# A change to a kernel

A Trainium2 kernel in raw Bass. Each change is traced through the code before it is run; then its result is given, and at the end why.

## The inputs

From the reference program:

~~~python
D_MODEL = 2048
BATCH = 1
SEQ = 512
DEPTH = 2
DEC_BATCH = 8
DEC_SEQ = 1
PAST_LEN = 4096
PAGE_SIZE = 128
HEAD_DIM = 128
H_HG = 4
H_ML = 6
H_RT = 6
W_HG = H_HG * HEAD_DIM
W_ML = H_ML * HEAD_DIM
W_RT = H_RT * HEAD_DIM
D_MIX = W_HG + W_ML + W_RT
CONV_W = 4
HG_CHUNK = 16
CHUNK = 64
ROPE_BASE = 10000.0
EPS = 1e-6
COL_SIZES = (W_HG, W_HG, W_HG,
             W_ML, W_ML, W_ML, H_ML, H_ML,
             W_RT, W_RT, W_RT,
             D_MIX)
N_IN = sum(COL_SIZES)
kernel_name = 'hymba_hgrn2_mlstm_retnet_step'
_drawn_inputs = setup_inputs
def setup_inputs(seed: int = 0) -> dict:
    key = jax.random.key(seed)
    ks = jax.random.split(key, 24)
    def nrm(k, shape, s):
        return s * jax.random.normal(k, shape, dtype=jnp.float32)
    return {
        'x_prompt': nrm(ks[0], (BATCH, SEQ, D_MODEL), 1.0),
        'x_sample': nrm(ks[1], (DEC_BATCH, DEC_SEQ, D_MODEL), 1.0),
        'state_hgrn': nrm(ks[2], (DEPTH, DEC_BATCH, H_HG, HEAD_DIM, HEAD_DIM), 0.5),
        'state_mlstm_C': nrm(ks[3], (DEPTH, DEC_BATCH, H_ML, HEAD_DIM, HEAD_DIM), 0.5),
        'state_mlstm_n': nrm(ks[4], (DEPTH, DEC_BATCH, H_ML, HEAD_DIM), 0.5),
        'state_mlstm_m': nrm(ks[5], (DEPTH, DEC_BATCH, H_ML), 1.0),
        'state_mlstm_conv': nrm(ks[6], (DEPTH, DEC_BATCH, CONV_W - 1, 2 * W_ML), 1.0),
        'state_ret': nrm(ks[7], (DEPTH, DEC_BATCH, H_RT, HEAD_DIM, HEAD_DIM), 0.5),
        'c_prompt': nrm(ks[8], (BATCH, D_MODEL), 1.0),
        'c_sample': nrm(ks[9], (DEC_BATCH, D_MODEL), 1.0),
        'g_norm': 1.0 + nrm(ks[10], (DEPTH, D_MODEL), 0.02),
        'w_ada': nrm(ks[11], (DEPTH, D_MODEL, 3 * D_MODEL), 0.5 * D_MODEL ** -0.5),
        'b_ada': nrm(ks[12], (DEPTH, 3 * D_MODEL), 0.02),
        'w_in': nrm(ks[13], (DEPTH, D_MODEL, N_IN), D_MODEL ** -0.5),
        'hgrn_lb': nrm(ks[14], (DEPTH, W_HG), 1.0),
        'mlstm_conv_w': nrm(ks[15], (DEPTH, CONV_W, 2 * W_ML), CONV_W ** -0.5),
        'mlstm_conv_b': nrm(ks[16], (DEPTH, 2 * W_ML), 0.02),
        'mlstm_b_i': nrm(ks[17], (DEPTH, H_ML), 0.1),
        'mlstm_b_f': jnp.linspace(3.0, 6.0, H_ML, dtype=jnp.float32)[None, :] + nrm(ks[18], (DEPTH, H_ML), 0.1),
        'mlstm_skip': 1.0 + nrm(ks[19], (DEPTH, W_ML), 0.02),
        'w_gn': 1.0 + nrm(ks[20], (DEPTH, D_MIX), 0.02),
        'w_out': nrm(ks[21], (DEPTH, D_MIX, D_MODEL), D_MIX ** -0.5),
        'g_final': 1.0 + nrm(ks[22], (D_MODEL,), 0.02),
    }
def setup_inputs(seed=0):
    import zlib
    import numpy as np
    out = dict(_drawn_inputs(seed))
    spreads = {}
    factors = {'mlstm_skip': 8.0, 'w_gn': 8.0, 'g_final': 2.826}
    for name, (base, spread) in spreads.items():
        noise = np.random.default_rng([zlib.crc32(name.encode()), seed]).standard_normal(out[name].shape)
        drawn = base * np.exp(spread * noise) if base else spread * noise
        out[name] = __import__('jax').numpy.asarray(drawn.astype(out[name].dtype))
    for name, factor in factors.items():
        out[name] = (out[name] * factor).astype(out[name].dtype)
    return out
~~~

## The kernel

This version passes the check below. Parts that the changes do not touch are left out, as marked.

~~~python
from contextlib import ExitStack
import numpy as np
import concourse.bass as bass
from concourse import mybir
F32 = mybir.dt.float32
F32R = mybir.dt.float32r
U8 = mybir.dt.uint8
ALU = mybir.AluOpType
ACT = mybir.ActivationFunctionType
P = 128
DEPTH, D, T, NS, HD = 2, 2048, 512, 8, 128
KB = D // P
TOK = T + NS
HALF = TOK // 2
QUART = TOK // 4
CH = 128
NC = T // CH
H_HG, H_ML, H_RT = 4, 6, 6
NH = H_HG + H_ML + H_RT
W_HG, W_ML, W_RT = H_HG * HD, H_ML * HD, H_RT * HD
COL_HG = (W_HG, 0, 2 * W_HG)
COL_ML = (3 * W_HG, 3 * W_HG + W_ML, 3 * W_HG + 2 * W_ML)
COL_GATES = 3 * W_HG + 3 * W_ML
COL_RT = tuple(COL_GATES + 2 * H_ML + j * W_RT for j in range(3))
COL_Z = COL_GATES + 2 * H_ML + 3 * W_RT
CONV_W = 4
PAD = CONV_W - 1
# ... lines 28 to 30 left out
LEVELS = 7
ADA_N = 512
ADA_GROUPS = 2 * D // ADA_N
ADA_K = 2
ADA_PIECES = KB // ADA_K
ADA_SLOTS = 5
# ... lines 37 to 42 stand in the diff
LOW_FIRST = 4
TILES = 4 * NH + KB
# ... lines 45 to 52 left out
C_ONE = C_SUM + 9
C_PAIR = C_ONE + 128
N_CST = C_PAIR + 2
HC_D, HC_IN, HC_ST, HC_CD, HC_G = 0, 128, 640, 641, 645
N_HC = 653
GR = 98
KINDS = ["rt"] + ["hg"] * H_HG + ["ml"] * H_ML + ["rt"] * (H_RT - 1)
FIRST_ML = KINDS.index("ml")
BASE = {"hg": 0, "ml": H_HG, "rt": H_HG + H_ML}
COUNT = {"hg": H_HG, "ml": H_ML, "rt": H_RT}
COLS = {"hg": COL_HG, "ml": COL_ML, "rt": COL_RT}
# ... lines 64 to 101 left out
def program(nc, x_prompt, x_sample, st_hg, st_c, st_n, st_m, st_conv, st_rt, c_prompt, c_sample, g_norm,
# ... lines 103 to 105 left out
    with ExitStack() as ctx:
        def sb(name, *shape, dt=F32):
            return ctx.enter_context(nc.sbuf_tensor(name, list(shape), dt))
        def sem(name):
            return ctx.enter_context(nc.semaphore(name))
        pj = ctx.enter_context(nc.psum_tensor("pj", [P, 4, 512], F32))
        mx = ctx.enter_context(nc.psum_tensor("mx", [P, 4, 512], F32))
        cst = sb("cst", P, N_CST)
        lmask = sb("lmask", P, LEVELS * 128, dt=U8)
        with nc.sbuf_tensor("rows", [P, 2 * KB * TOK], F32) as rows_t:
            pass
        hh = sb("hh", P, KB, TOK, dt=F32R)
        hl = sb("hl", P, KB, TOK, dt=F32R)
        o = sb("o", P, KB, TOK)
        raw = sb("raw", P, RAW, KB * P // 2)
        with nc.sbuf_tensor("weight_pieces", [P, 4 * KB * P], F32) as pieces_t:
            pass
        whi = sb("whi", P, 2, KB * P, dt=F32R)
        wlo = sb("wlo", P, 2, KB * P, dt=F32R)
        xv = sb("xv", P, 2 * (PAD + TOK) + 3 * TOK)
        x0, x1 = xv[:, 0:PAD + TOK], xv[:, PAD + TOK:2 * (PAD + TOK)]
        v, q, k = (xv[:, 2 * PAD + m * TOK:2 * PAD + (m + 1) * TOK] for m in (2, 3, 4))
        t1, t2, t3, t4 = (sb(n, P, TOK) for n in ("t1", "t2", "t3", "t4"))
        with nc.sbuf_tensor("whi_third", [P, LEVELS * T], F32R) as third_t:
            pass
        whi_third = third_t[:, T * 2 + 384:T * 2 + 384 + KB * P]
        lev = sb("lev", P, LEVELS, T)
        qd, dt = sb("qd", P, T), sb("dt", P, T)
        z, zw = sb("z", P, TOK), sb("zw", P, TOK)
        a = t1[:, 0:T].rearrange("p (c t) -> p c t", c=NC)
        kt = t2[:, 0:T].rearrange("p (c t) -> p c t", c=NC)
# ... lines 137 to 142 stand in the diff
        big = lev[:, 4:6, :].rearrange("p a b -> p (a b)")
        r6, iw6 = (o[0:H_ML, n, 0:T] for n in (4, 5))
        levf = lev[:].rearrange("p a b -> p (a b)")
# ... lines 146 to 158 stand in the diff
        rstd = sb("rstd", P, NC + 1)
        prm = sb("prm", P, N_PRM)
# ... lines 161 to 167 left out
        sct = sb("sct", P, KB, 32)
        mod = sb("mod", P, 3 * KB, 9)
        ag = sb("ag", P, KB, 9)
# ... lines 171 to 174 left out
        eps = gb[:, 1:2]
# ... lines 176 to 187 left out
        ones = cst[:, C_ONE:C_ONE + 128]
        pair = cst[0:GR, C_PAIR:C_PAIR + 2]
        ssum = cst[:, C_SUM:C_SUM + 9]
# ... lines 191 to 198 stand in the diff
        ada_used = sem("ada_used")
        adb_in = [sem(f"adb_in{j}") for j in range(ADA_SLOTS)]
        raw_in = [sem(f"raw_in{j}") for j in range(2)]
        hi_done, lo_done = sem("hi_done"), sem("lo_done")
        tile_done = sem("tile_done")
# ... lines 204 to 208 left out
        xt_ready, xt_taken = sem("xt_ready"), sem("xt_taken")
        silu_log, silu_sig, silu_exp = sem("silu_log"), sem("silu_sig"), sem("silu_exp")
        sct_made, sct_ready, sct_taken = sem("sct_made"), sem("sct_ready"), sem("sct_taken")
        init_done, lb_diff, lb_ln = sem("init_done"), sem("lb_diff"), sem("lb_ln")
        lb_log, lb_exp = sem("lb_log"), sem("lb_exp")
        prm_tr, prm_taken = sem("prm_tr"), sem("prm_taken")
        ada_taken, ada_sum = sem("ada_taken"), sem("ada_sum")
        rs_made = sem("rs_made")
        sq_acc, sq_sum = sem("sq_acc"), sem("sq_sum")
        h_hi, hn_ready, h_ready, hs_ready = sem("h_hi"), sem("hn_ready"), sem("h_ready"), sem("hs_ready")
        taken = sem("taken")
# ... lines 220 to 227 left out
        gsem = {n: sem("g_" + n) for n in ("proj", "both", "rows", "a1", "v1", "a2", "tr", "col", "v2")}
# ... lines 229 to 234 left out
        xrow = rows_t[:, 0:4 * D].rearrange("p (b d) -> p b d", b=4)
        half_h = KB * TOK // 2
# ... lines 237 to 244 stand in the diff
        FIN_BANKS = (mx[:, 0], mx[:, 1], pj[:, 0], pj[:, 1], mx[:, 2], pj[:, 2], pj[:, 3])
# ... lines 246 to 267 left out
        def ada_slot(piece):
            s = piece % ADA_SLOTS
            first = 2 * ADA_N * s if s < 3 else (2 * (PAD + TOK) if s == 3 else 0)
            at = (levf if s < 3 else xv)[:, first:first + 2 * ADA_N]
# ... lines 272 to 277 stand in the diff
            return 3 * (h - FIRST_ML) + x
        def head_of(l, h):
            kind = KINDS[h]
# ... lines 281 to 290 left out
        def high_of(t):
            return whi_third if t % TILES == 2 else whi[:, t % 2, :]
        def ht(g, j):
            return g * 4 + j + 3
        block = ctx.enter_context(nc.Block())
        @block.sync
        def _(e):
            def load(t, par, src):
                e.wait_ge(lo_done, t - 1)
                for b in range(2):
                    e.dma_start(raw[:, 2 * par + b, :].rearrange("p (k n) -> p k n", k=KB // 2),
                                src[:, b * KB // 2:(b + 1) * KB // 2, :]).then_inc(raw_in[par], 16)
# ... lines 303 to 320 left out
            def first_piece(p):
                at = piece_at[piece_slot[p]]
                earlier = [x for x in range(p) if piece_slot[x] == piece_slot[p]]
                if earlier:
# ... lines 325 to 338 stand in the diff
            e.dma_start(srow, x_sample.rearrange("b t d -> (b t) d")).then_inc(x_in, 16)
            e.dma_start(xrow, x_prompt[0].rearrange("(b p) d -> p b d", p=P)).then_inc(x_in, 16)
            for p in range(FIRST_PIECES):
                first_piece(p)
                if p == 5:
# ... lines 344 to 352 stand in the diff
                if l:
                    e.wait_ge(gsem["v2"], l)
                e.dma_start(gw[:], wi[:, :, COL_GATES:COL_GATES + 2 * H_ML]).then_inc(gates_in, 16)
# ... lines 356 to 358 left out
                e.dma_start(conv_s[l, :, 0:PAD - 1, :], st_conv[l, :, 1:PAD, :]).then_inc(stored, 16)
                state = {"hg": (st_hg, hg_s), "ml": (st_c, c_s), "rt": (st_rt, rt_s)}
                def fetch(h):
                    kind, i, n, g, _t = head_of(l, h)
                    e.wait_ge(stored, 16 * stores_before(g - 1 if h else g))
                    e.wait_ge(head_done, g)
                    e.dma_start(ss2[:, g % 2], state[kind][0][l, :, i].rearrange("b k v -> k b v")).then_inc(state_in[g % 2], 16)
                    if kind == "ml":
                        if n:
                            e.wait_ge(as_["cvc"], n)
                        for j in range(2):
                            cs = slice(i * HD + j * W_ML, (i + 1) * HD + j * W_ML)
                            e.dma_start(cvr[:, j, :], st_conv[l, :, :, cs].rearrange("b r d -> (b r) d")).then_inc(hist_in, 16)
                        for s in range(2):
                            e.dma_start(nr2[s:GR:32, g % 2, :], st_n[l, s::2, i, :]).then_inc(nrow_in[g % 2], 16)
                    if kind == "rt":
                        e.dma_start(hc2[:, g % 2, :], hc_d[i]).then_inc(hc_in[g % 2], 16)
                def store(h):
# ... lines 377 to 382 left out
                    if kind == "ml":
                        e.wait_ge(as_["cvo"], n + 1)
                        for j in range(2):
                            cs = slice(i * HD + j * W_ML, (i + 1) * HD + j * W_ML)
                            e.dma_start(conv_p[l, 0, :, cs], cvo[0:PAD, j, :]).then_inc(stored, 16)
                            e.dma_start(conv_s[l, :, PAD - 1, cs], cvo[PAD:PAD + NS, j, :]).then_inc(stored, 16)
                    e.wait_ge(vs["ss"], g + 1)
                    e.dma_start(state[kind][1][l, :, i].rearrange("b k v -> k b v"), ss2[:, g % 2]).then_inc(stored, 16)
                    if kind == "ml":
                        e.wait_ge(vs["nrow"], n + 1)
                        for s in range(2):
                            e.dma_start(n_s[l, s::2, i, :], nr2[s:GR:32, g % 2, :]).then_inc(stored, 16)
# ... lines 395 to 398 left out
                    else:
# ... lines 400 to 415 stand in the diff
                            e.dma_start(rows_kept[l, 0:H_ML, :], r6).then_inc(rows_saved, 16)
# ... lines 417 to 420 left out
                        e.dma_start(iw, rows_kept[l, H_ML + i, :].partition_broadcast(P)).then_inc(rows_in, 16)
# ... lines 422 to 429 stand in the diff
                    def gate_load(x):
# ... lines 431 to 433 left out
                        if session == 0:
                            e.wait_ge(prm_taken, 2 * (l + 1))
                            e.wait_ge(head_done, l * NH + FIRST_ML + 1)
                        e.wait_ge(gate_used, l * SESSIONS + session)
                        block, k = divmod(session, 8)
# ... lines 439 to 520 left out
        @block.gpsimd
# ... lines 522 to 533 stand in the diff
                e.tensor_tensor(hl[:, kb, :], o[:, kb, :], hh[:, kb, :].bitcast(F32), ALU.subtract).then_inc(o_lo, 1)
# ... lines 535 to 548 left out
        def _(e):
            def quarter(par, part, ready=None, parts=4):
                for kb in range(KB // parts * part, KB // parts * (part + 1)):
                    if ready is not None:
                        ready(kb)
                    for b in range(2):
                        for m, (w, x) in enumerate(((whi, hh), (wlo, hh), (whi, hl))):
                            last = e.matmul(pj[:, 2 * par + b, 0:HALF], w[:, par, kb * P:(kb + 1) * P],
                                            x[:, kb, b * HALF:(b + 1) * HALF],
                                            start=(kb == 0 and m == 0), stop=(kb == KB - 1 and m == 2))
                return last
            def tr(out, src, n):
                return e.transpose(out, src, cst[0:n, C_ID:C_ID + n])
# ... lines 562 to 573 left out
            for kb in range(KB):
                if kb >= 4:
                    e.wait_ge(xt_taken, kb - 3)
                for b in range(4):
                    last = tr(pj[:, kb % 4, b * P:(b + 1) * P], xrow[:, b, kb * P:(kb + 1) * P], P)
                last.then_inc(xt_ready, 1)
# ... lines 580 to 591 stand in the diff
                t0 = l * TILES
                def params():
                    e.wait_ge(prm_in, 128)
                    tr(mx[:, 1, 0:N_PRM], prow[0:N_PRM, :], N_PRM)
                    tr(mx[:, 1, 128:128 + N_BIAS], brow[0:N_BIAS, :], N_BIAS).then_inc(prm_tr, 1)
                def params_next():
                    e.wait_ge(prm_in, (l + 2) * 128)
# ... lines 599 to 631 stand in the diff
                    if session >= SESSIONS:
# ... lines 633 to 646 left out
                def ada_pair(pair):
# ... lines 648 to 652 left out
                    for piece in (2 * pair, 2 * pair + 1):
                        e.wait_ge(adb_in[piece % ADA_SLOTS], 16 * (piece // ADA_SLOTS + 1))
                        for j in range(ADA_K):
                            kb = ADA_K * (piece % ADA_PIECES) + j
                            r = 32 * (kb % 4)
                            last = e.matmul(mx[r:r + 32, n % 2, :], sct[:, kb, :], ada_slot(piece)[:, j, :],
                                            start=(kb < 4), stop=(kb >= KB - 4))
                        last.then_inc(ada_used, 1)
# ... lines 661 to 676 stand in the diff
                def tile(t, j, g, hooks):
                    tile_wait(t + j, j, g)
                    for part in range(8):
                        last = quarter(j % 2, part, parts=8)
                        if part == 7:
                            last.then_inc(tile_done, 1)
                        elif part % 2 and j == 3 and g % NH == NH - 1:
                            last.then_inc(z_quarter, 1)
                        for hook in hooks.get(part, ()):
                            hook()
                def third(t, g):
                    e.wait_ge(hi_done, t + 1)
                    for m, (w, x) in enumerate(((whi_third, hh), (whi_third, hl), (wlo[:, 0, :], hh))):
                        if m == 2:
                            e.wait_ge(lo_done, t + 1)
                        for kb in range(KB):
                            for b in range(2):
# ... lines 694 to 712 stand in the diff
                    for kb in range(KB):
                        for m, x in enumerate((hh, hl)):
# ... lines 715 to 720 left out
                    e.wait_ge(gsem["both"], l + 1)
# ... lines 722 to 724 left out
                    last.then_inc(gsem["rows"], 1)
# ... lines 726 to 736 left out
                             start=True, stop=True).then_inc(gsem["tr"], 1)
                def hooks_of(h):
# ... lines 739 to 842 left out
                        def back():
# ... lines 844 to 848 left out
                            tr(mx[:, 3, 0:GR], hos[0:GR, :], GR).then_inc(ps["back"], 1)
                        def ml_conv():
                            e.wait_ge(taken, ht(g, 1))
# ... lines 852 to 854 left out
                        if kind == "hg":
                            own = ({}, {2: (level_scores((-1, 0)),),
                                        **{lv + 2: (level_scores((lv,)),) for lv in range(1, 6)}},
                                   {0: (level_scores((6,)),), 2: (rows,), 5: (states_u,), 7: (outputs,)})
# ... lines 859 to 864 stand in the diff
                    own, late = hooks_of(h)
                    if h == 1:
                        own[0][1] = (gate_rows_project,)
                        own[0][4] = (forget_rows,)
                        own[1][2] = (lambda: e.wait_ge(gsem["a1"], l + 1),) + own[1][2]
                    if h == FIRST_ML - 1:
                        own[0][3] = (gate_columns,)
                        own[1][2] = (lambda: e.wait_ge(gsem["col"], l + 1),) + own[1][2]
# ... lines 873 to 882 stand in the diff
                    if part == 0:
                        e.wait_ge(lo_done, t0 + 4 * NH + n + 1)
                        if n >= 2:
                            e.wait_ge(out_added, l * KB + n - 1)
                        else:
                            e.wait_ge(taken, (l + 1) * NH * 4 + n + 1)
                    last = quarter(n % 2, part, (lambda kb: o_ready(e, l, kb)) if n == 0 else None)
                    if part == 3:
                        last.then_inc(tile_done, 1)
# ... lines 892 to 974 left out
        def _(e):
            def act(out, in_, func, **kw):
                return e.activation(out, in_, func, **kw)
# ... lines 978 to 990 left out
            act(o[:, :, T:TOK], mx[:, 3, 0:NS * KB].rearrange("p (k s) -> p k s", s=NS), ACT.Copy).then_inc(sct_taken, 1)
            for kb in range(KB):
                e.wait_ge(xt_ready, kb + 1)
                act(o[:, kb, 0:T], pj[:, kb % 4, :], ACT.Copy).then_inc(xt_taken, 1)
            def high(t, half, par, used=True):
                e.wait_ge(raw_in[par], half * 32)
                if used:
                    e.wait_ge(tile_done, t - 1)
                act(high_of(t), raw[:, 2 * par:2 * par + 2, :].rearrange("p a b -> p (a b)"), ACT.Copy).then_inc(hi_done, 1)
            def high_o(l, kb):
                act(hh[:, kb, :], o[:, kb, :], ACT.Copy).then_inc(o_hi, 1)
# ... lines 1002 to 1019 stand in the diff
                    e.wait_ge(ada_sum, before + n - 1)
# ... lines 1021 to 1032 stand in the diff
                        high(l * TILES + j, l * TILES // 2 + 1, j)
                    norm(l)
                    ada_take(ADA_GROUPS - 1, (qd, dt), mx, 0)
# ... lines 1036 to 1044 stand in the diff
                    act(lbc[:, 2, :], lbc[:, 2, :], ACT.Exp, scale=-1.0)
                    e.drain()
                    act(lbc[:, 2, :], lbc[:, 2, :], ACT.Ln, bias=1.0).then_inc(lb_ln, 1)
                    e.wait_ge(lb_log, 1)
                    act(lbv[:], lbc[:, 0:2, :], ACT.Exp).then_inc(lb_exp, 1)
                def gate_logs():
                    e.wait_ge(gsem["proj"], l + 1)
                    e.wait_ge(y_saved, (l + 1) * 16)
                    for j in range(4):
                        last = act(g_both[:, j * QUART:(j + 1) * QUART], mx[32 * j:32 * j + 2 * H_ML, 0, 0:QUART], ACT.Identity,
                                   bias=gb[0:2 * H_ML, 0:1])
                    last.then_inc(gsem["both"], 1)
                    e.wait_ge(gsem["rows"], l + 1)
# ... lines 1058 to 1072 left out
                def head(h):
                        kind, i, n, g, t0 = head_of(l, h)
                        hc = hc2[:, g % 2]
                        def take(j, dst, off, scale=1.0, swapped=None):
                            t = t0 + j
                            src = (mx[:, 0], mx[:, 1]) if (h, j) == (0, 2) else (pj[:, 2 * (j % 2)], pj[:, 2 * (j % 2) + 1])
                            e.wait_ge(tile_done, t + 1)
                            for b in range(2):
                                cs = slice(b * HALF, (b + 1) * HALF)
                                last = act(dst[:, off + b * HALF:off + (b + 1) * HALF], src[b][:, 0:HALF],
                                           ACT.Copy, scale=scale)
                                if swapped is not None:
                                    act(swapped[0:64, cs], src[b][64:128, 0:HALF], ACT.Copy, scale=scale)
                                    last = act(swapped[64:128, cs], src[b][0:64, 0:HALF], ACT.Copy, scale=scale)
# ... lines 1087 to 1094 stand in the diff
                            if g:
                                e.wait_ge(ps["tr"], g)
                            e.wait_ge(taken, ht(g, 2))
# ... lines 1098 to 1213 left out
        def _(e):
            def tt(out, a_, b_, op):
                return e.tensor_tensor(out, a_, b_, op)
            def ts(out, a_, s1, s2, op0, op1=None):
                return e.tensor_scalar(out, a_, s1, s2, op0, op1) if op1 is not None else e.tensor_scalar(out, a_, s1, None, op0)
            def stt(out, a_, s, b_, op0, op1):
                return e.scalar_tensor_tensor(out=out, in0=a_, scalar=s, in1=b_, op0=op0, op1=op1)
# ... lines 1221 to 1252 left out
            e.wait_ge(sct_taken, 1)
            for kb in range(KB):
                e.wait_ge(xt_taken, kb + 1)
                square(kb, kb < KB - 1)
                if kb >= KB - 2:
                    e.sem_inc(sq_acc, 1)
# ... lines 1259 to 1270 stand in the diff
                    e.wait_ge(ada_sum, ADA_GROUPS - 1)
                    e.wait_ge(prm_taken, 4)
                    tt(mod[:, 0:2 * KB - 4, :], adds[:, 0:2 * KB - 4], bias2[:, 0:2 * KB - 4], A_)
# ... lines 1274 to 1277 left out
                if l:
                    tt(hs_all[:, 0:KB - 4], o[:, 0:KB - 4, T:TOK], ag[:, 0:KB - 4, 1:9], M)
                    e.drain()
                    e.wait_ge(rs_made, l + 1)
# ... lines 1282 to 1298 stand in the diff
                        tt(mod[:, 2 * KB - 4:2 * KB, :], mx[:, 1, 9 * (2 * KB - 4):18 * KB].rearrange("p (k s) -> p k s", s=9), bias2[:, 2 * KB - 4:2 * KB], A_)
                        e.drain()
                        stt(ag[:, KB - 4:KB], mod[:, 2 * KB - 4:2 * KB, :], 1.0, prm2[:, KB - 4:KB], A_, M)
                        e.drain()
# ... lines 1303 to 1309 stand in the diff
                    e.drain()
                    e.tensor_copy(hh[:, ks, T:TOK], hs)
# ... lines 1312 to 1325 stand in the diff
                    e.memset(lbc[:, 1, :], 0.0)
# ... lines 1327 to 1377 left out
                    e.wait_ge(gsem["tr"], l + 1)
# ... lines 1379 to 1733 left out
~~~

## The check

Each version is built for the chip and then run in the instruction-level simulator with its race detector on. The run must end, and the outputs must be finite and agree with the reference within bounds. A version can fail by a data race, a semaphore race, a deadlock, NaN or inf, wrong values, a read of memory that it has not written, or a refusal by the build. The simulator fills memory that was never written with NaN and refuses most reads of bytes that still belong to an earlier tile.

## Change 1, to the kernel above

~~~diff
--- before.py
+++ after.py
@@ -37,6 +37,7 @@
 ADA_PAIRS = ADA_GROUPS * ADA_PIECES // 2
 ADA_LATE = 2
 FIRST_PIECES = 32
+FIRST_BLOCKS = ((0, 8), (8, 4), (12, 4))
 SESSIONS = 32
 RAW = 4
 LOW_CUT = 4
@@ -137,6 +138,8 @@
         vt = v[:, 0:NC * (HD + 1)].rearrange("p (c t) -> p c t", c=NC)
         ho = k[:, 0:T].rearrange("p (c t) -> p c t", c=NC)
         st = sb("st", P, NC, HD + 1)
+        with nc.sbuf_tensor("wlo_third", [P, KB * P], F32R) as wlo_third:
+            pass
         ss2 = sb("ss", P, 2, NS, HD)
         apart = sb("apart", P, 3, 4 * 32)
         ct = sb("ct", P, HD)
@@ -146,13 +149,15 @@
         q_pairs = levf[:, 0:2 * HD]
         rope_t = levf[:, 2 * HD:2 * HD + 2 * TOK]
         iw = levf[:, 2 * HD + 2 * TOK:2 * HD + 2 * TOK + T]
+        with nc.sbuf_tensor("spare_piece", [P, D], F32) as spare_t:
+            pass
         hc2 = sb("hc", P, 2, N_HC)
         cvr = sb("cvr", NS * PAD, 2, HD)
         cvc = sb("cvc", P, 2, NS * PAD)
         cvo = sb("cvo", PAD + NS, 2, HD)
-        nr2 = sb("nr", P, 2, HD)
         sr = sb("sr", P, 3, HD)
         sw = sb("sw", P, HD)
+        nr2 = sb("nr", P, 2, HD)
         sm = sb("sm", P, 64)
         bst = sb("bst", P, NC + 1, 6)
         bag = sb("bag", P, NC + 1, 2)
@@ -191,8 +196,8 @@
         spare = sem("spare")
         lm_taken, const_in, x_in, prm_in, gates_in = sem("lm_taken"), sem("const_in"), sem("x_in"), sem("prm_in"), sem("gates_in")
         c_in, lm_in = sem("c_in"), sem("lm_in")
-        piece_in = [sem(f"piece_in{j}") for j in range(12)]
-        piece_used, block_taken, block_tr = sem("piece_used"), sem("block_taken"), sem("block_tr")
+        piece_in = [sem(f"piece_in{j}") for j in range(14)]
+        piece_used, block_taken, block_tr, mod_made = sem("piece_used"), sem("block_taken"), sem("block_tr"), sem("mod_made")
         gate_in = [sem(f"gate_in{j}") for j in range(2)]
         rows_saved, rows_in = sem("rows_saved"), sem("rows_in")
         gate_used, gate_added, gate_tr, gate_ready = sem("gate_used"), sem("gate_added"), sem("gate_tr"), sem("gate_ready")
@@ -237,8 +242,9 @@
         crow, srow = rows_t[0:9, 2 * half_h:2 * half_h + D], rows_t[0:NS, 2 * half_h + D:2 * half_h + 2 * D]
         piece_at = [raw[:, 2 * j:2 * j + 2, :].rearrange("p a b -> p (a b)") for j in range(2)]
         piece_at += [pieces_t[:, j * D:(j + 1) * D] for j in range(4)]
-        piece_at += [rows_t[:, x:x + D] for x in (0, D, half_h, half_h + D, 3 * half_h, 3 * half_h + D)]
-        piece_slot = [0, 1, 2, 3, 4, 5, 10, 11, 6, 7, 8, 9, 10, 11, 6, 7, 8, 9, 10, 11, 6, 7, 8, 9, 10, 11, 8, 9, 10, 11, 8, 9]
+        piece_at += [rows_t[:, x:x + D] for x in (0, D, 8 * TOK, 12 * TOK, 24 * TOK, 28 * TOK)]
+        piece_at += [xv[:, 0:D], spare_t[:]]
+        piece_slot = [0, 1, 2, 3, 4, 5, 10, 11, 12, 13, 6, 7, 8, 9, 10, 11, 12, 13, 8, 9, 10, 11, 12, 13, 9, 11, 12, 13, 9, 11, 12, 13]
         yrow, ysrow = xrow, srow
         FIN = [(b, m) for b in (0, 1, 4, 2, 3) for m in range(4)]
         FIN_EARLY = 8
@@ -272,6 +278,16 @@
             return at.rearrange("p (k n) -> p k n", k=ADA_K)
         def ada_quarter(pair):
             return 3 + pair * 53 // 29 if pair < ADA_PAIRS - ADA_LATE else 4 * KB - 6
+        def piece_of(piece):
+            if piece < 16:
+                return 0, piece // 8, piece % 8, 2
+            return 1 + (piece - 16) // 8, piece // 4 % 2, piece % 4, 4
+        def column_block(u):
+            first, count = FIRST_BLOCKS[u // 2]
+            n = count * P // 4
+            at = u * n if u < 2 else (u - 2) * n
+            pieces = 8 * (u + 1) if u < 2 else 16 + 4 * (u - 1)
+            return first, count, slice(at, at + n), pieces
         def loads_of(piece):
             return piece_slot[:piece].count(piece_slot[piece])
         def session_of(h, x):
@@ -325,14 +341,11 @@
                     e.wait_ge(piece_used, earlier[-1] + 1)
                 elif piece_slot[p] in (6, 7, 8, 9):
                     e.wait_ge(xt_ready, KB)
-                wa = w_ada[0].rearrange("(k p) n -> p k n", p=P)
-                if p < KB:
-                    src, dst = wa[:, p, 0:D], at
-                else:
-                    b, k = divmod(p - KB, KB // 2)
-                    src = wa[:, 2 * k:2 * k + 2, D + b * D // 2:D + (b + 1) * D // 2]
-                    dst = at.rearrange("p (k n) -> p k n", k=2)
-                e.dma_start(dst, src).then_inc(piece_in[piece_slot[p]], 16)
+                block, which, i, ks = piece_of(p)
+                first, count = FIRST_BLOCKS[block]
+                c0 = which * D + first * P
+                src = w_ada[0].rearrange("(k p) n -> p k n", p=P)[:, ks * i:ks * (i + 1), c0:c0 + count * P]
+                e.dma_start(at.rearrange("p (k n) -> p k n", k=ks), src).then_inc(piece_in[piece_slot[p]], 16)
             e.dma_start(cst[:], cst_d).then_inc(const_in, 16)
             e.dma_start(crow[0:1, :], c_prompt).then_inc(c_in, 16)
             e.dma_start(crow[1:9, :], c_sample).then_inc(c_in, 16)
@@ -344,9 +357,11 @@
                     params(0)
                 if p == 11:
                     e.dma_start(levf[:, 0:LEVELS * 128], lm_d).then_inc(lm_in, 16)
-                if p == 17:
+                if p == 9:
                     e.wait_ge(piece_used, 2)
                     first_tiles(0)
+                if p == 17:
+                    load(2, 0, w_in[0].rearrange("(k p) n -> p k n", p=P)[:, :, COLS[KINDS[0]][2]:COLS[KINDS[0]][2] + HD])
             for l in range(DEPTH):
                 wi = w_in[l].rearrange("(k p) n -> p k n", p=P)
                 wo = w_out[l].rearrange("(k p) n -> p k n", p=P)
@@ -400,16 +415,17 @@
                         e.wait_ge(vs["chain"], g + 1)
                         out = hg_p if kind == "hg" else rt_p
                         e.dma_start(out[l, 0, i], st[:, NC - 1, 0:HD]).then_inc(stored, 16)
-                fetch(0)
                 if l == 0:
                     e.wait_ge(lm_taken, 1)
                 else:
+                    fetch(0)
                     e.wait_ge(ada_used, ADA_GROUPS * ADA_PIECES)
                 e.dma_start(rope_t, rope_d).then_inc(rope_in, 16)
                 for h in range(NH):
                     kind, i, n, g, t = head_of(l, h)
                     cols, slot = COLS[kind], BASE[kind] + i
-                    load(t + 2, 0, wi[:, :, i * HD + cols[2]:(i + 1) * HD + cols[2]])
+                    if l or h:
+                        load(t + 2, 0, wi[:, :, i * HD + cols[2]:(i + 1) * HD + cols[2]])
                     if kind == "ml":
                         if h == FIRST_ML:
                             e.wait_ge(gsem["a2"], l + 1)
@@ -422,8 +438,8 @@
                     load(t + 3, 1, wi[:, :, COL_Z + slot * HD:COL_Z + (slot + 1) * HD])
                     if h == 0:
                         if l == 0:
-                            e.wait_ge(xt_taken, KB)
-                            e.wait_ge(sct_taken, 1)
+                            e.wait_ge(tile_done, 3)
+                            fetch(0)
                         else:
                             e.wait_ge(out_added, l * KB)
                         e.dma_start(y_kept[l], o[:].rearrange("p k t -> p (k t)")).then_inc(y_saved, 16)
@@ -522,12 +538,12 @@
         def _(e):
             def low(t, par):
                 e.wait_ge(hi_done, t + 1)
-                if t % TILES == 2:
+                if t == TILES + 2:
                     e.wait_ge(tile_done, t - 1)
                 w = raw[:, 2 * par:2 * par + 2, :].rearrange("p a b -> p (a b)")
                 for c in range(LOW_CUT):
                     cs = slice(c * KB * P // LOW_CUT, (c + 1) * KB * P // LOW_CUT)
-                    last = e.tensor_tensor(wlo[:, par, cs], w[:, cs], high_of(t)[:, cs].bitcast(F32), ALU.subtract)
+                    last = e.tensor_tensor((wlo_third if t == 2 else wlo[:, par, :])[:, cs], w[:, cs], high_of(t)[:, cs].bitcast(F32), ALU.subtract)
                 last.then_inc(lo_done, 1)
             def low_o(l, kb):
                 e.wait_ge(o_hi, l * KB + kb + 1)
@@ -580,12 +596,11 @@
             e.wait_ge(sct_made, 1)
             e.wait_ge(sct_taken, 1)
             def norm(n):
-                if n:
-                    e.wait_ge(prm_taken, 4)
+                e.wait_ge(prm_taken, 4 if n else 2)
                 for m, src in enumerate((zw, z)):
                     e.wait_ge(sq_acc, 2 * n + m + 1)
                     for b in range(2):
-                        last = e.matmul(mx[:, 2 + b if n == 0 else 3 * b, 0:HALF], ones, src[:, b * HALF:(b + 1) * HALF],
+                        last = e.matmul(mx[:, 3 * b if n else b, 0:HALF], ones, src[:, b * HALF:(b + 1) * HALF],
                                         start=(m == 0), stop=(m == 1))
                 last.then_inc(sq_sum, 1)
             for l in range(DEPTH):
@@ -599,33 +614,25 @@
                     tr(mx[:, 3, 0:N_PRM], prow[0:N_PRM, :], N_PRM)
                     tr(mx[:, 3, 128:128 + N_BIAS], brow[0:N_BIAS, :], N_BIAS).then_inc(prm_tr, 1)
                 def first_piece(p):
+                    block, which, i, ks = piece_of(p)
+                    u = 2 * block + which
+                    cs, pieces = column_block(u)[2:]
                     e.wait_ge(piece_in[piece_slot[p]], 16 * (loads_of(p) + 1))
-                    at = piece_at[piece_slot[p]]
-                    if p < KB:
-                        w = at.rearrange("p (c j n) -> p j c n", j=4, n=P)
+                    if i == 0 and u >= 2:
+                        e.wait_ge(block_taken, block)
+                    for x in range(ks):
+                        w = piece_at[piece_slot[p]].rearrange("p (k c j n) -> p k j c n", k=ks, j=4, n=P)[:, x]
                         for j in range(4):
-                            last = e.matmul(mx[32 * j:32 * j + 32, 0, :].rearrange("p (c n) -> p c n", n=P), sct[:, p, :], w[:, j],
-                                            start=(p == 0), stop=(p == KB - 1))
-                    else:
-                        b, k = divmod(p - KB, KB // 2)
-                        if p == KB:
-                            e.wait_ge(prm_taken, 2)
-                        if p == KB + KB // 2:
-                            e.wait_ge(block_taken, 1)
-                        for x in range(2):
-                            w = at.rearrange("p (k c j n) -> p k j c n", k=2, j=4, n=P)[:, x]
-                            for j in range(4):
-                                last = e.matmul(mx[32 * j:32 * j + 32, 1 - b, 0:2 * P].rearrange("p (c n) -> p c n", n=P),
-                                                sct[:, 2 * k + x, :], w[:, j], start=(k == 0 and x == 0), stop=(k == 7 and x == 1))
+                            last = e.matmul(mx[32 * j:32 * j + 32, 2, cs].rearrange("p (c n) -> p c n", n=P), sct[:, ks * i + x, :], w[:, j],
+                                            start=(i == 0 and x == 0), stop=(p == pieces - 1 and x == ks - 1))
                     last.then_inc(piece_used, 1)
-                def block_columns(b):
-                    e.wait_ge(block_taken, b + 1)
-                    if b == 0:
-                        e.wait_ge(rs_made, 1)
-                    for c in range(2 if b else 4):
-                        src = z[:, (2 * (b - 1) + c) * P:(2 * (b - 1) + c + 1) * P] if b else zw[:, c * P:(c + 1) * P]
-                        at = (2 * (b - 1) + c) * P if b else c * P
-                        last = tr(mx[:, 3 if b else 2, at:at + P], src, P)
+                def block_columns(u):
+                    cs = column_block(u)[2]
+                    e.wait_ge(block_taken, u + 1)
+                    if u >= 2:
+                        e.wait_ge(mod_made, u // 2)
+                    for c in range(cs.start, cs.stop, P):
+                        last = tr(mx[:, 3, c:c + P], (qd if u < 2 else dt)[:, c:c + P], P)
                     last.then_inc(block_tr, 1)
                 def gate_session(h, x):
                     session = session_of(h, x)
@@ -661,16 +668,15 @@
                     if n and pair % 4 == 1:
                         ada_columns(n - 1, (qd, dt), 2, 0)
                 if l == 0:
-                    for p in range(27):
+                    for p in range(16):
                         first_piece(p)
                         if p == 9:
+                            block_columns(0)
                             params()
                         if p == 12:
                             norm(0)
-                        if p == 17:
-                            block_columns(0)
-                        if p == 24:
-                            block_columns(1)
+                    block_columns(1)
+                    first_piece(16)
                 def tile_wait(t, j, g):
                     e.wait_ge(lo_done, t + 1)
                     e.wait_ge(taken, g * 4 + (j + 1))
@@ -694,19 +700,63 @@
                                 last = e.matmul(mx[:, b, 0:HALF], w[:, kb * P:(kb + 1) * P], x[:, kb, b * HALF:(b + 1) * HALF],
                                                 start=(kb == 0 and m == 0), stop=(kb == KB - 1 and m == 2))
                     last.then_inc(tile_done, 1)
+                def third_block(kb):
+                    for b in range(2):
+                        for m, (w, x) in enumerate(((whi_third, hh), (wlo_third, hh), (whi_third, hl))):
+                            last = e.matmul(mx[:, b, 0:HALF], w[:, kb * P:(kb + 1) * P], x[:, kb, b * HALF:(b + 1) * HALF],
+                                            start=(kb == 0 and m == 0), stop=(kb == KB - 1 and m == 2))
+                    return last
+                def by_pass(t, par, hooks):
+                    e.wait_ge(hi_done, t + 1)
+                    e.wait_ge(taken, 4)
+                    for m, (w, x) in enumerate(((whi, hh), (whi, hl), (wlo, hh))):
+                        if m == 2:
+                            e.wait_ge(lo_done, t + 1)
+                        for kb in range(KB):
+                            for b in range(2):
+                                last = e.matmul(pj[:, 2 * par + b, 0:HALF], w[:, par, kb * P:(kb + 1) * P],
+                                                x[:, kb, b * HALF:(b + 1) * HALF],
+                                                start=(kb == 0 and m == 0), stop=(kb == KB - 1 and m == 2))
+                            if (m, kb) == (2, KB - 1):
+                                last.then_inc(tile_done, 1)
+                            for hook in hooks.get((m, kb), ()):
+                                hook()
+                def pair_block(kb):
+                    firsts = [first for first, _ in FIRST_BLOCKS] if l == 0 else [0, 8]
+                    if kb in firsts:
+                        e.wait_ge(hs_ready, l * len(FIRST_BLOCKS) + firsts.index(kb) + 1)
+                    e.wait_ge(h_ready, l * KB + kb + 1)
+                    return [quarter(par, kb, parts=KB) for par in range(2)]
                 tile_wait(t0, 0, l * NH)
                 tile_wait(t0 + 1, 1, l * NH)
-                for kb in range(KB):
-                    if kb % 8 == 0:
-                        e.wait_ge(hs_ready, 2 * l + kb // 8 + 1)
-                    e.wait_ge(h_ready, l * KB + kb + 1)
-                    last = [quarter(par, kb, parts=KB) for par in range(2)]
-                    if l == 0 and kb < 5:
-                        first_piece(27 + kb)
-                    if l == 0 and kb == 6:
-                        block_columns(2)
+                if l == 0:
+                    e.wait_ge(lo_done, 3)
+                    e.wait_ge(rs_made, 1)
+                    for kb in range(10):
+                        pair_block(kb)
+                        third_block(kb)
+                        for p in ((17,), (18,), (19,), (20,), (21,), (22, 23), (), (24, 25), (26, 27), (28, 29))[kb]:
+                            first_piece(p)
+                        if kb == 4:
+                            block_columns(2)
+                        if kb == 6:
+                            block_columns(3)
+                    block_columns(4)
+                    first_piece(30)
+                    first_piece(31)
+                    pair_block(10)
+                    block_columns(5)
+                    for kb in range(11, KB):
+                        last = pair_block(kb)
+                else:
+                    for kb in range(KB):
+                        last = pair_block(kb)
                 last[0].then_inc(tile_done, 1)
                 last[1].then_inc(tile_done, 1)
+                if l == 0:
+                    for kb in range(10, KB):
+                        last = third_block(kb)
+                    last.then_inc(tile_done, 1)
                 def gate_rows_project():
                     e.wait_ge(head_done, l * NH + 2)
                     e.wait_ge(gates_in, (l + 1) * 64)
@@ -859,6 +909,8 @@
                             return own, {5: (back,)}
                         if kind == "ml":
                             return ({}, {1: (ml_conv,)}, {1: (scores, rows), 5: (states_u,), 7: (outputs,)}), {3: (ml_os,), 7: (back,)}
+                        if g == 0:
+                            return ({}, {}, {(0, 7): (scores, rows), (2, 3): (states_u,)}), {0: (outputs,), 5: (back,)}
                         return ({}, {}, {1: (scores, rows), 5: (states_u,), 7: (outputs,)}), {5: (back,)}
                 for h in range(NH):
                     kind, i, n, g, t = head_of(l, h)
@@ -873,10 +925,13 @@
                     if h >= FIRST_ML:
                         for j, part, x in ((0, 7, 0), (1, 3, 1), (1, 7, 2)):
                             own[j][part] = own[j].get(part, ()) + (lambda x=x: gate_session(h, x),)
-                    if h == 0:
+                    if h == 0 and l:
                         third(t + 2, g)
-                    for j in range(1 if h else 3, 4):
-                        tile(t, j, g, own[j - 1])
+                    if g == 0:
+                        by_pass(t + 3, 1, own[2])
+                    else:
+                        for j in range(1 if h else 3, 4):
+                            tile(t, j, g, own[j - 1])
                     if h + 1 < NH:
                         tile(t + 4, 0, g + 1, late)
                 def out_part(n, part):
@@ -1002,18 +1057,18 @@
             def norm(n):
                 e.wait_ge(sq_sum, n + 1)
                 for b in range(2):
-                    act(t3[:, b * HALF:(b + 1) * HALF], mx[:, 2 + b if n == 0 else 3 * b, 0:HALF], ACT.Ln, scale=1.0 / D, bias=eps)
+                    act(t3[:, b * HALF:(b + 1) * HALF], mx[:, 3 * b if n else b, 0:HALF], ACT.Ln, scale=1.0 / D, bias=eps)
                 e.drain()
                 act(t3[:], t3[:], ACT.Exp, scale=-0.5).then_inc(rs_made, 1)
             def params(bank):
                 act(prm[:], mx[:, bank, 0:N_PRM], ACT.Copy).then_inc(prm_taken, 1)
                 act(bia[:], mx[:, bank, 128:128 + N_BIAS], ACT.Copy).then_inc(prm_taken, 1)
-            def block_take(b):
-                e.wait_ge(piece_used, KB + b * KB // 2)
-                if b == 0:
-                    act(zw[:, 0:T], mx[:, 0, :], ACT.Copy).then_inc(block_taken, 1)
-                else:
-                    act(z[:, 2 * (b - 1) * P:2 * b * P], mx[:, 2 - b, 0:2 * P], ACT.Copy).then_inc(block_taken, 1)
+            def block_take(u):
+                cs, pieces = column_block(u)[2:]
+                e.wait_ge(piece_used, pieces)
+                if u >= 4:
+                    e.wait_ge(block_tr, u - 2)
+                act((qd if u < 2 else dt)[:, cs], mx[:, 2, cs], ACT.Copy).then_inc(block_taken, 1)
             def ada_take(n, at, banks, before):
                 e.wait_ge(ada_used, (before + n + 1) * ADA_PIECES)
                 if n >= 2:
@@ -1021,12 +1076,13 @@
                 act(at[n % 2][:, 0:512], banks[:, n % 2, :], ACT.Copy).then_inc(ada_taken, 1)
             for l in range(DEPTH):
                 if l == 0:
+                    block_take(0)
                     e.wait_ge(prm_tr, 1)
                     params(1)
-                    norm(0)
-                    block_take(0)
                     for j in range(2):
                         high(j, 1, j, False)
+                    norm(0)
+                    high(2, 2, 0, False)
                     block_take(1)
                 else:
                     for j in range(2):
@@ -1036,9 +1092,9 @@
                 for kb in range(KB):
                     e.wait_ge(hn_ready, l * KB + kb + 1)
                     act(hh[:, kb, 0:T], (t1, t2)[kb % 2][:, 0:T], ACT.Identity, bias=mod[:, kb, 0:1]).then_inc(h_hi, 1)
-                    if l == 0 and kb == 7:
-                        block_take(2)
-                    if kb == KB - 1:
+                    if l == 0 and kb in (5, 7, 9, 11):
+                        block_take({5: 2, 7: 3, 9: 4, 11: 5}[kb])
+                    if l and kb == KB - 1:
                         high(l * TILES + 2, l * TILES // 2 + 2, 0, False)
                 if l:
                     e.wait_ge(lb_diff, 1)
@@ -1087,8 +1143,8 @@
                             last.then_inc(taken, 1)
                             if h or j > 1:
                                 high(t + 2, (t + 2) // 2 + 1, j % 2)
-                            elif j == 0:
-                                high(t + 3, (t + 3) // 2 + 1, 1)
+                            elif j == (0 if l else 1):
+                                high(t0 + 3, (t0 + 3) // 2 + 1, 1)
                         def by_four(ap):
                             return ap.rearrange("p m (j x) -> p m j x", x=ap.shape[2] // 4)[:, :, :, 0:2]
                         def rows(scaled):
@@ -1259,12 +1315,17 @@
             for l in range(DEPTH):
                 bias2 = bc(bia[:, 0:3 * KB], 2, 9)
                 prm2 = bc(prm[:, R_NORM:R_NORM + KB], 2, 9)
+                def add_block(u):
+                    first, count, cs, _pieces = column_block(u)
+                    k0 = KB * (u % 2) + first
+                    e.wait_ge(block_tr, u + 1)
+                    tt(mod[:, k0:k0 + count, :], mx[:, 3, cs].rearrange("p (k x) -> p k x", x=32)[:, :, 0:9],
+                       bias2[:, k0:k0 + count], A_).then_inc(mod_made, 1)
                 if l == 0:
                     e.wait_ge(lm_in, 16)
                     ts(lmask[:], levf[:, 0:LEVELS * 128], 0.5, None, ALU.is_gt).then_inc(lm_taken, 1)
                     e.wait_ge(prm_taken, 2)
-                    e.wait_ge(block_tr, 1)
-                    tt(mod[:, 0:KB, :], mx[:, 2, :].rearrange("p (k x) -> p k x", x=32)[:, :, 0:9], bias2[:, 0:KB], A_)
+                    add_block(0)
                     e.wait_ge(rs_made, 1)
                 else:
                     adds = mx[:, 2, 0:18 * KB].rearrange("p (k s) -> p k s", s=9)
@@ -1282,17 +1343,14 @@
                 else:
                     tt(hs_all, o[:, :, T:TOK], bc(t3[:, T:TOK], 1, KB), M)
                     e.drain()
-                e.memset(x0[:, 0:PAD], 0.0)
-                e.memset(x1[:, 0:PAD], 0.0)
-                for part in range(2):
-                    ks = slice(8 * part, 8 * part + 8)
+                for part, (first, count) in enumerate(FIRST_BLOCKS if l == 0 else ((0, 8), (8, 8))):
+                    ks = slice(first, first + count)
                     if l == 0:
-                        e.wait_ge(block_tr, part + 2)
-                        tt(mod[:, KB + 8 * part:KB + 8 * part + 8, :],
-                           mx[:, 3, 2 * P * part:2 * P * (part + 1)].rearrange("p (k x) -> p k x", x=32)[:, :, 0:9],
-                           bias2[:, KB + 8 * part:KB + 8 * part + 8], A_)
+                        if part:
+                            add_block(2 * part)
+                        add_block(2 * part + 1)
                         e.drain()
-                        stt(ag[:, ks], mod[:, KB + 8 * part:KB + 8 * part + 8, :], 1.0, prm2[:, ks], A_, M)
+                        stt(ag[:, ks], mod[:, KB + first:KB + first + count, :], 1.0, prm2[:, ks], A_, M)
                         e.drain()
                     elif part:
                         e.wait_ge(ada_sum, ADA_GROUPS)
@@ -1303,7 +1361,7 @@
                         tt(hs_all[:, KB - 4:KB], o[:, KB - 4:KB, T:TOK], ag[:, KB - 4:KB, 1:9], M)
                         e.drain()
                     hs = hs_all[:, ks]
-                    stt(t1[:, 0:T], o[:, 8 * part, 0:T], ag[:, 8 * part, 0:1], t3[:, 0:T], M, M).then_inc(hn_ready, 1)
+                    stt(t1[:, 0:T], o[:, first, 0:T], ag[:, first, 0:1], t3[:, 0:T], M, M).then_inc(hn_ready, 1)
                     tt(hs, hs, bc(t3[:, T:TOK], 1, 8) if l else ag[:, ks, 1:9], M)
                     e.drain()
                     tt(hs, hs, mod[:, ks, 1:9], A_)
@@ -1312,14 +1370,16 @@
                     e.drain()
                     tt(hl[:, ks, T:TOK], hs, hh[:, ks, T:TOK].bitcast(F32), S_)
                     e.drain().then_inc(hs_ready, 1)
-                    for kb in range(8 * part, 8 * part + 9):
-                        if 8 * part < kb < 8 * part + 8:
+                    for kb in range(first, first + count + 1):
+                        if first < kb < first + count:
                             stt((t1, t2)[kb % 2][:, 0:T], o[:, kb, 0:T], ag[:, kb, 0:1], t3[:, 0:T], M, M).then_inc(hn_ready, 1)
-                        if kb > 8 * part:
+                        if kb > first:
                             e.wait_ge(h_hi, l * KB + kb)
                             stt(hl[:, kb - 1, 0:T], (t1, t2)[(kb - 1) % 2][:, 0:T], mod[:, kb - 1, 0:1],
                                 hh[:, kb - 1, 0:T].bitcast(F32), A_, S_).then_inc(h_ready, 1)
                         e.drain()
+                e.memset(x0[:, 0:PAD], 0.0)
+                e.memset(x1[:, 0:PAD], 0.0)
                 lb0, lb1 = prm[:, R_LB:R_LB + H_HG], prm[:, R_LB + H_HG:R_LB + 2 * H_HG]
                 if l == 0:
                     e.memset(lbc[:, 0, :], -1e30)
~~~

### Trace

1. The diff, in order.
 - `FIRST_BLOCKS`: the layer-0 modulation is cut into (0,8), (8,4), (12,4).
 - `wlo_third` lies over `ss2`; `spare_t` lies over `hc2`, `cvr`, `cvc`, `cvo` and the start of `sr`; `nr2` moves behind `sw`.
 - 14 `piece_in` semaphores, a new `mod_made`, and new piece slots in `rows_t`, `xv` and `spare_t`.
 - `piece_of` and `column_block`: which columns and which part of a bank each piece feeds.
 - SP: new piece order, first tiles at p=9, tile 2 at p=17, `fetch(0)` behind `tile_done` 3.
 - Pool: `low(2)` writes `wlo_third`.
 - PE: norm 0 in mx banks 0 and 1, all pieces in mx bank 2, all column transposes in mx bank 3, tile 2 interleaved in banks 0 and 1, and `by_pass` for tile 3.
 - ACT: `block_take` goes to `qd`/`dt`; `high(2)` moves earlier.
 - DVE: `add_block`, three blocks, and the pad memsets moved to the end.

2. Space. `wlo_third` has 2048 elements and `ss2` has 2*8*128 = 2048, so it covers that tensor exactly. `spare_t` has 2048; hc2 1306 + cvr 256 + cvc 48 + cvo 256 = 1866, so it reaches at most 182 elements into `sr` (384) and no further. Neither is kept allocated, so the footprint does not grow. Any initial fill of `sr` is in lines left out; `nr2` is clear of the alias.

3. Shapes. Block 0 pieces are 2*1024 = 2048 elements and later ones 4*512 = 2048. For u=0, n=256, `cs` = 0:256; u=1, 256:512; u=2..5 are 128 wide at 0, 128, 256, 384. `(k c j n)` gives c=2 or c=1, and the output has the same c. The transpose puts block 4c+j at 128c+32j, which is what `add_block` reads with x=32. Stops fall at pieces 7, 15, 19, 23, 27, 31. These agree.

4. Do piece slots collide with `hh`/`hl`? Slots 8 and 9 start at 8*520 and 12*520, that is `hh` 8..11 and 12..15; slots 10 and 11 are `hl` 8..11 and 12..15. `hh` 0..7 is written after `add_block(1)`, behind `block_tr` 2, so after pieces 10 and 11. `hh`/`hl` 8..11 follow `block_tr` 4 (first `hn_ready` there after it), after pieces 18 and 20. The last four follow `block_tr` 6, after piece 31. Slots 10 and 11 begin at 12480, past `srow`'s end at 12416. Ordered.

5. Slot 12 covers `xv[:, 0:2048]`, including x0 and x1. Could a memset spoil a piece? The memsets now stand after the third block, behind `block_tr` 6, and piece 30 precedes that. Slot 13 and `hc2`: `fetch(0)` waits `e.wait_ge(tile_done, 3)`, after piece 31 and the last read of `wlo_third`. Closed.

6. Deadlock over pieces? SP at p=17 has `load(2, 0)` waiting `lo_done` 1, which needs `high(0)`; ACT reaches that after `piece_used` 8 and the parameters. p=16 waits `piece_used` 9, p=17 waits 10. PE runs pieces 0..15 without `block_taken` 2, then `block_columns(1)` waits for it; ACT gives it after `high(2)`, whose `raw_in[0]` 64 comes from p=17's load. No cycle.

7. The loop over kb. Pieces 17..29 run through kb=9; the tuple at kb=6 is empty. `block_columns(2)` at kb=4 needs `block_take(2)`, after ACT kb=5, needing 20 pieces: reached at kb=2. `block_columns(3)` at kb=6 needs ACT kb=7 and 24 pieces: reached at kb=5. `pair_block(8)` needs `hs_ready` 2, behind `block_tr` 4: given. `block_columns(4)` needs ACT kb=9 and 28 pieces: given at kb=8. Pieces 30 and 31 precede `block_columns(5)`, whose take is at ACT kb=11 with `hn_ready` 12 from block 1. `pair_block(12)` needs `hs_ready` 3. Layer 1 waits 3+1 and 3+2 against two more increments. All are met.

8. Tile 3. `high(3)` follows take 1 and waits `tile_done` 2; `by_pass` waits `hi_done` 4 and `taken` 4, then `lo_done` 4. `low(3)` is ordered through `hi_done` 4. The hooks' inner waits are left out. No failure shows.

9. mx bank 2. Piece 7 raises `piece_used` to 8, and `block_take(0)` then reads `mx[:, 2, 0:256]` on ACT. Does PE hold off from bank 2 meanwhile? Piece 8 is u=1, writing `mx[32*j:32*j+32, 2, 256:512]`. Its guard is `if i == 0 and u >= 2: e.wait_ge(block_taken, block)`, so u=1 waits only for its DMA. ACT's read of bank 2 and PE's write of bank 2 touch different columns of the same four quadrants, and nothing orders them.
 The Trainium skill's PSUM page states that a TensorE write against a ScalarE read of one bank and quadrant raises PSUM_COLLISION at disjoint columns too, and that guards go by bank, not address. The old code wrote b=0 to bank 1 while bank 0 was taken.

10. The same recurs. `block_take(2)` reads 0:128 while pieces 20 to 23 write 128:256; piece 20 waits only `block_taken` 1. `block_take(4)` reads 256:384, and pieces 28 and 29, writing 384:512, wait only `block_taken` 2.

11. mx bank 3. `add_block(0)` reads `mx[:, 3, 0:256]` on DVE. `block_columns(1)` writes 256:512 there, waiting only `block_taken` 2; `mod_made` is waited for from u=2 on. ACT's chain to `block_taken` 2 passes `sq_acc`, which DVE raises before `add_block(0)`, not after. So PE's write is not ordered after DVE's read. `block_columns(3)` waits `mod_made` 1, while `add_block(2)`'s read of bank 3 is signalled by increment 3. The new waits cover equal columns only.

12. Do equal columns hold? u=2 over u=0: `block_taken` 1 and `mod_made` 1. u=4 over u=1: `block_taken` 2 and `mod_made` 2. A `start` on a new group clears bits only, and the earlier group is complete. Values would be right where no collision occurs.

13. Weighing. Aliases, counts and queue order close. What remains is unordered access to one PSUM bank by two engines, first met in bank 2 between `block_take(0)` and piece 8, then in bank 3. A checker that looks only at equal bytes would let it through, so a pass is well possible. By the bank rule, the forecast is a PSUM bank conflict, a data race.

Verdict before the run: it fails with a data race (chance of passing: 47 in 100).

### Result

The version failed with a data race.

~~~text
PsumBankConflict: PSUM bank conflict (core 0): PE WRITE(mx) and the earlier Activation READ(mx) both use PSUM bank 6, partitions 0-31, and nothing orders them: the earlier instruction is Activation instruction #23 and engine PE is only synchronized with Activation instructions through #18.
Prior Instruction I-22523 : ACT Activation wait:S[piece_used]>=8 out=[dt.float32@qd_set:[[512, 128], [1, 256]]] in=[dt.float32@mx_set+1024:[[2048, 128], [1, 256]], 0, 1, 0] func=ActivationFunctionType.Copy  update:S[block_taken]++1
Current Instruction I-2524 :  PE Matmult wait:S[piece_in12]>=16 out=[dt.float32@mx_set+1280:[[2048, 32], [1, 256]]] in=[dt.float32@xv_set:[[2606, 128], [512, 2], [1, 128]], dt.float32@sct_set:[[512, 128], [1, 32]]] start_tensor_calc=True stop_tensor_calc=False tile_size=(128, 32) tile_position=(0, 0) 
~~~

## Trying a fix

Step 9 found it: bank 6 is mx bank 2. Activation I-22523 is block_take(0), reading mx+1024; I-2524 is piece 8 (piece_in12), writing mx+1280. Steps 10 and 11 name further siblings. Every new column block needs the previous block's read finished, in both banks.

~~~diff
--- before.py
+++ after.py
@@ -619,6 +619,6 @@
                     cs, pieces = column_block(u)[2:]
                     e.wait_ge(piece_in[piece_slot[p]], 16 * (loads_of(p) + 1))
-                    if i == 0 and u >= 2:
-                        e.wait_ge(block_taken, block)
+                    if i == 0 and u:
+                        e.wait_ge(block_taken, u)
                     for x in range(ks):
                         w = piece_at[piece_slot[p]].rearrange("p (k c j n) -> p k j c n", k=ks, j=4, n=P)[:, x]
@@ -630,6 +630,6 @@
                     cs = column_block(u)[2]
                     e.wait_ge(block_taken, u + 1)
-                    if u >= 2:
-                        e.wait_ge(mod_made, u // 2)
+                    if u:
+                        e.wait_ge(mod_made, u)
                     for c in range(cs.start, cs.stop, P):
                         last = tr(mx[:, 3, c:c + P], (qd if u < 2 else dt)[:, c:c + P], P)
~~~

Pieces 8, 16, 20, 24 and 28 now follow takes 0 to 4, and each column transpose follows the preceding add_block. The tightest new waits are piece 28 on take 4, whose 28 pieces end at kb=8, and block_columns(5) on add_block(4), whose block_tr 5 precedes it; neither makes a cycle. Left-out initial fills under spare_t and the hooks' inner waits could still hide a second fault, so passing is only moderately likely. Chance of passing: 68 in 100.

The patched version passed the check.

The pass confirms that each column block after the first, held until the previous take and `add_block` are done, clears the reported conflict without a deadlock. It cures the fault; the patched version was not run on a chip. Given up is running pieces 8, 20 and 28 beside a take of other columns in the same bank. No run tested the `mod_made` hunk alone. The try calls piece 28's wait one of the tightest, but piece 20 looks further ahead: PE reaches it at kb=3 and now waits for take 2, which stands after ACT's kb=5. ACT reaches that take once pieces 0 to 19 are used, which holds from kb=2, so no cycle arises there either.

## Why change 1 failed

The rule, from the Trainium skill's PSUM page, is that two engines on one bank and quadrant must be ordered, disjoint columns included. Before the change the second group had bank 1, and the third group, which used bank 0 again, waited with `e.wait_ge(block_taken, 1)`. A run on the chip would be harmed whenever the accesses overlap: that page measures a hardware error, with colliding readers mostly getting wrong data.

The trace in hindsight. The forecast was right. Step 9 decided it, with the pair the message names.

Step 10 is false in "while pieces 20 to 23 write 128:256": pieces 22 and 23 come at kb=5, after `block_columns(2)` at kb=4 has waited for `block_taken` 3, so only 20 and 21 are unordered. Its "waits only `block_taken` 1" for piece 20 and "wait only `block_taken` 2" for pieces 28 and 29 give the guard alone: before them `block_columns(1)` had made PE wait for 2 and `block_columns(3)` for 4. `block_take(4)` is the fifth increment, so that conflict remains, by reading.

Steps 10 and 11's further conflicts were not run by themselves; the patched version orders them all, with `block_taken` u and `mod_made` u. The result settles step 13's doubt over a checker of equal bytes: it tests bank and quadrant.

To carry over. When a change packs successive matmul groups or transposes into different columns of one PSUM bank, check that each is ordered with every other engine's access to that bank on the same quadrants, not merely to the same columns.
